# A change to a kernel

A Trainium2 kernel in Tile. Each change is traced through the code before it is run; then its result is given, and at the end why.

## The inputs

From the reference program:

~~~python
D_MODEL = 1024
BATCH = 1
SEQ = 256
DEPTH = 2
N_MEM = 256
D_MIX = D_MODEL
CONV_HEADS = 4
CONV_DIM = D_MIX // 4
CONV_WIDTH = 3
REC_HEADS = 4
REC_DIM = D_MIX // 2
REC_HEAD_DIM = REC_DIM // REC_HEADS
REC_EXPAND = 128
REC_FDIM = REC_HEADS * REC_EXPAND
CHUNK = 64
POOL_DIM = D_MIX - CONV_DIM - REC_DIM
POOL_WINDOWS = (2, 4, 8, 16)
POOL_GROUP = POOL_DIM // len(POOL_WINDOWS)
D_IN = 3 * CONV_DIM + 2 * REC_FDIM + 2 * REC_DIM + POOL_DIM
CA_HEADS = 4
CA_HEAD_DIM = D_MODEL // CA_HEADS
D_FF = 2816
ALPHA = (2.0 * DEPTH) ** 0.25
BETA = (8.0 * DEPTH) ** -0.25
LN_EPS = 1e-5
RMS_EPS = 1e-6
HEAD_DIM = 64
ROPE_THETA = 10000.0
EPS = 1e-6
Q_BLOCK = 128
A_HEADS = 4
MOBA_BLOCK = 256
MOBA_TOPK = 3
B_HEADS = 8
B_KV_HEADS = 2
WINDOW = 128
C_HEADS = 4
C_HALF = HEAD_DIM // 2
N_BRANCH = 3
CONV_W = 3
A_W = A_HEADS * HEAD_DIM
B_QW = B_HEADS * HEAD_DIM
B_KVW = B_KV_HEADS * HEAD_DIM
C_W = C_HEADS * HEAD_DIM
IN_COLS = sum(IN_SIZES)
_drawn_inputs = setup_inputs
def setup_inputs(seed=0):
    out = dict(first_inputs(seed))
    for name, value in second_inputs(seed + 1).items():
        if name != "x":
            out[name + "_2"] = value
    return out
def setup_inputs(seed=0):
    import zlib
    import numpy as np
    out = dict(_drawn_inputs(seed))
    spreads = {}
    factors = {'rec_norm_g': 8.0,
     'pool_scale': 8.0,
     'attn_norm_2': 2.759,
     'qn_a_2': 8.0,
     'kn_a_2': 8.0,
     'qn_b_2': 8.0,
     'kn_b_2': 8.0,
     'sinks_2': 5.985,
     'qn_c_2': 6.21,
     'kn_c_2': 5.924,
     'lam_k1_2': 6.246,
     'subln_2': 4.83,
     'mlp_norm_2': 3.692,
     'conv_b_2': 6.39}
    for name, (base, spread) in spreads.items():
        noise = np.random.default_rng([zlib.crc32(name.encode()), seed]).standard_normal(out[name].shape)
        drawn = base * np.exp(spread * noise) if base else spread * noise
        out[name] = __import__('jax').numpy.asarray(drawn.astype(out[name].dtype))
    for name, factor in factors.items():
        out[name] = (out[name] * factor).astype(out[name].dtype)
    return out
~~~

## The kernel

This version passes the check below. Parts that the changes do not touch are left out, as marked.

~~~python
from contextlib import ExitStack
import numpy as np
import concourse.bass as bass
import concourse.tile as tile
from concourse import mybir
from concourse.masks import make_identity
F32 = mybir.dt.float32
F32R = mybir.dt.float32r
U8 = mybir.dt.uint8
AF = mybir.ActivationFunctionType
OP = mybir.AluOpType
AX = mybir.AxisListType
PSUM = bass.MemoryType.PSUM
D = 1024
DEPTH = 2
DFF = 2816
NC_FF = DFF // 256
ALPHA = (2.0 * DEPTH) ** 0.25
POOL_WINDOWS = (2, 4, 8, 16)
FFN_DEPTH, MLP_DEPTH = 3, 4
LEVELS = (1, 2, 4, 8, 16)
NEG = -1.0e30
LAM_INIT = [0.8 - 0.6 * float(np.exp(-0.3 * i)) for i in range(DEPTH)]
MIX_ORDER = (0, 1, 6, 7, 2, 3, 4, 5)
def _slabs(w, kts=None):
    k, n = w.shape
    kts = list(range(k // 128)) if kts is None else list(kts)
    t = w.reshape(k // 128, 128, n // 512, 512)[kts]
    t = t.reshape(len(kts) // 2, 2, 128, n // 512, 512).transpose(3, 0, 2, 1, 4)
    return t.reshape(-1, 128, 1024)
def _slabs256(w):
    return w.reshape(2, 4, 128, 256).transpose(0, 2, 1, 3).reshape(2, 128, 1024)
def _ffn_order(depth):
    order = [("G", c) for c in range(depth)]
    for c in range(NC_FF):
        order.append(("D", c))
        if c + depth < NC_FF:
            order.append(("G", c + depth))
    return order
def _ffn_slabs(gate, up, down, depth):
    k = gate.shape[0]
    both = np.concatenate([gate.reshape(k, NC_FF, 1, 256), up.reshape(k, NC_FF, 1, 256)], axis=2)
    g = _slabs(both.reshape(k, NC_FF * 512)).reshape(NC_FF, 4, 128, 1024)
    d = down.reshape(NC_FF, 2, 128, 1024)
    return np.concatenate([(g if kind == "G" else d)[c] for kind, c in _ffn_order(depth)], axis=0)
def _qb_perm():
    cols = []
    for j in range(4):
        for h in (j, 4 + j):
            cols.extend(range(64 * h, 64 * h + 64))
    return np.array(cols)
# ... lines 52 to 86 left out
    def cols(v):
        return np.swapaxes(v.reshape(DEPTH, -1, 128), 1, 2)
# ... lines 89 to 101 left out
    def sw(v):
        h = v.shape[1] // 2
        return np.concatenate([v[:, h:], v[:, :h]], axis=1)
# ... lines 105 to 129 left out
    def rope(dim):
        inv = 1.0 / (f(10000.0) ** (np.arange(0, dim, 2, dtype=f) / f(dim)))
        ang = np.arange(256, dtype=f)[:, None] * inv.astype(f)[None, :]
        c, s = np.cos(ang).astype(f), np.sin(ang).astype(f)
        return np.concatenate([c, c], axis=1), np.concatenate([-s, s], axis=1)
# ... lines 135 to 140 left out
class Chain:
    def __init__(self, kern, gen):
        self.k, self.gen, self.ready, self.done = kern, gen, kern.t, False
    def step(self):
        k = self.k
# ... lines 146 to 148 left out
        except StopIteration:
            d, self.done = None, True
        if d is None or self.done:
            self.ready = max(k.mark, k.t)
        elif isinstance(d, At):
            self.ready = max(d, k.t)
        elif isinstance(d, float):
            self.ready = k.t + d
        else:
            self.ready = max(k.t, k.when[d.tensor.name])
        k.mark = outer
class Seg:
    def __init__(self, units, deps=None, post=None):
        self.units, self.deps, self.post = units, deps, post
class Engine:
    def __init__(self, kern, key, eng):
        self.k, self.key, self.eng = kern, key, eng
    def __getattr__(self, name):
        fn = getattr(self.eng, name)
        def call(*args, **kw):
            r = fn(*args, **kw)
            self.k.issued(self.key, name, [a for a in list(args) + list(kw.values()) if hasattr(a, "tensor")],
                          kw.get("accum_out") is not None)
            return r
        return call
class Engines:
    def __init__(self, kern, nc):
        self.tensor = Engine(kern, "pe", nc.tensor)
        self.scalar = Engine(kern, "act", nc.scalar)
        self.vector = Engine(kern, "dve", nc.vector)
        self.gpsimd = Engine(kern, "pool", nc.gpsimd)
        self.sync = Engine(kern, "sp", nc.sync)
class Kernel:
    LAG = 3
    RAW = 4
    SLACK = 0.6
    SLOTS = 42
    LATENCY = {"pe": 0.25, "act": 0.25, "dve": 0.2, "pool": 0.25}
    def __init__(self, ctx, tc, ins, out, nblocks, debug=None):
        self.tc, self.ins, self.out = tc, ins, out
        self.raw_nc = tc.nc
        self.nc = Engines(self, tc.nc)
        self.debug = debug
        self.nblocks = nblocks
        self.small = ctx.enter_context(tc.tile_pool(name="small", bufs=1))
        self.big = ctx.enter_context(tc.tile_pool(name="big", bufs=self.SLOTS))
        self.mid = ctx.enter_context(tc.tile_pool(name="mid", bufs=12))
        self.banks = ctx.enter_context(tc.tile_pool(name="banks", bufs=8, space=PSUM))
        ctx.enter_context(tc.manual_schedule())
        self.mark = 0.0
        self.free = dict.fromkeys(("pe", "act", "dve", "pool", "sp", "dma"), 0.0)
        self.when = {}
        self.read = {}
        self.by = {}
        self.psum = set()
        self.chains = []
        self.raw = {}
        self.blk = {}
        self.uses = {}
        self.nload = 0
        self.nprep = 0
        self.live = 0
        self.ring = 12
        self.nblk = 0
        self.used = 0
        self.half = ([], [])
        self.pos = [0, 0]
        self.ends = []
        self.todo = None
    def b4(self, name, dtype=F32):
        return self.big.tile([128, 1024], dtype, tag="b", name=name)
    def k2(self, name, dtype=F32):
        return self.mid.tile([128, 512], dtype, tag="m", name=name)
    def tiny(self, shape, name, bufs=2, dtype=F32, tag=None):
        return self.small.tile(shape, dtype, tag=tag or name, name=name, bufs=bufs)
    def bank(self, name):
        t = self.banks.tile([128, 512], F32, tag="p", name=name)
        self.psum.add(t.tensor.name)
        return t
    @property
    def t(self):
        return self.free["pe"]
    @t.setter
    def t(self, v):
        self.free["pe"] = v
    def issued(self, key, name, aps, accum):
        names = [a.tensor.name for a in aps]
        start = self.free[key]
        if name == "dma_start":
            start = max(self.free["dma"], self.t, self.when.get(names[1], 0.0))
            size = 4e-6 * float(np.prod(aps[0].shape))
            self.free["dma"] = start + size / 0.33
            end = start + 2.0 + size / 0.33
            self.when[names[0]] = end
            return
        for n in names:
            if self.by.get(n) != key:
                start = max(start, self.when.get(n, 0.0))
        start = max(start, self.read.get(names[0], 0.0))
        size = max(int(np.prod(a.shape[1:])) for a in aps)
        ptr = sum(1 for a in aps[1:] if int(np.prod(a.shape[1:])) == 1) if size > 1 else 0
        if key == "pe":
            n = int(np.prod(aps[2].shape[1:])) if name == "matmul" else 256
            if name == "matmul" and aps[1].dtype == F32:
                n *= 4
            dur = 0.0026 + n / 2400.0
        elif key == "act":
            dur = (size + 80) / 1200.0 + 0.093 * (ptr + accum)
        elif key == "dve":
            fast = name in ("tensor_scalar", "tensor_copy") and names[1] not in self.psum
            cyc = size * (0.5 if fast else 8.0 if name == "reciprocal" else 1.0)
            dur = (cyc + 68 + 62 * ptr) / 960.0
        else:
            dur = 0.3 + 0.165 * size
        end = start + dur
        self.free[key] = end
        for n in names[1:]:
            self.read[n] = max(end, self.read.get(n, 0.0))
        end += self.LATENCY[key]
        self.when[names[0]] = max(end, self.when.get(names[0], 0.0))
        self.by[names[0]] = key
        self.mark = max(self.mark, end)
    def load_more(self, most=None):
        while self.nload < min(self.nblocks, most or self.nprep + self.RAW):
            n = self.nload
            self.raw[n] = self.b4("raw")
            self.nc.sync.dma_start(self.raw[n], self.ins["w_stream"][n])
            self.nload += 1
    def prep_one(self):
# ... lines 278 to 281 left out
        raw = self.raw.pop(n)
        for e in ("act", "dve"):
            self.free[e] = max(self.free[e], self.t - 1.0)
        mark = self.mark
        nc.scalar.activation(hi, raw, AF.Copy)
# ... lines 287 to 292 left out
    def prep_more(self):
        while self.nprep < self.nblocks and self.live < self.ring:
            spare = self.nprep - self.used
            if spare >= 5 and self.free["dve"] > self.t + 0.3:
                break
            self.prep_one()
    def take(self, k):
        b = list(range(self.nblk, self.nblk + k))
        self.nblk += k
        return b
    def spawn(self, gen):
        c = Chain(self, gen)
        self.chains.append(c)
        return c
    def pump(self, slack=0.0):
        again, any_ = True, False
        while again:
            again = False
            for c in list(self.chains):
                while not c.done and c.ready + slack <= self.t:
                    c.step()
                    again = any_ = True
                if c.done and c in self.chains:
                    self.chains.remove(c)
        self.prep_more()
        return any_
    def idle(self, until=None):
        nxt = [c.ready for c in self.chains]
        if until is not None:
            nxt.append(until)
        assert nxt, ("nothing left to wait for", self.pos, self.live, self.ring, self.nprep, self.nblocks)
        self.t = max(self.t + 0.01, min(nxt))
        self.pump()
    def finish(self, c):
        while not c.done:
            self.idle()
    def run(self, hf, seg):
# ... lines 330 to 333 left out
        for i, (b, off, n, xf, out, start, stop) in enumerate(seg.units):
            while b not in self.blk:
                self.prep_one()
            self.used = max(self.used, b + 1)
            hi, lo = self.blk[b]
            xh, xl = xf()
            o = out()
            nc.tensor.matmul(o, xh, hi[:, off:off + n], start=start, stop=False)
            nc.tensor.matmul(o, xl, hi[:, off:off + n], start=False, stop=False)
            nc.tensor.matmul(o, xh, lo[:, off:off + n], start=False, stop=stop)
            if last[b] == i:
                self.uses[b] = self.uses.get(b, 0) + 1
                if self.uses[b] == 2:
                    del self.blk[b]
                    self.live -= 1
            if seg.post and i == len(seg.units) - 1:
                seg.post()
            self.pump(self.SLACK)
    def target(self):
        left = self.ends[self.pos[0]] - self.pos[0]
        return self.LAG if left <= self.LAG else 1
    def phase(self, a, b, free=False):
        assert len(a) == len(b)
        end = len(self.half[0]) + len(a)
        if free:
            end += 99
        self.ends.extend([end] * len(a))
        self.half[0].extend(a)
        self.half[1].extend(b)
    def peek(self, hf):
        while self.pos[hf] >= len(self.half[hf]):
            if self.todo is None or hf == 1:
                return None
            if next(self.todo, None) is None:
                self.todo = None
        return self.half[hf][self.pos[hf]]
    def startable(self, hf, seg):
# ... lines 371 to 376 left out
        if b1 >= self.nprep and self.live + b1 + 1 - self.nprep > self.ring:
            return None
        while b0 >= self.nprep:
            self.prep_one()
        end = max(end, self.when[self.blk[b0][1].tensor.name])
# ... lines 382 to 384 left out
    def main(self, program):
        self.todo = program
        while True:
            self.pump(self.SLACK)
            a, b = self.peek(0), self.peek(1)
            if a is None and b is None:
# ... lines 391 to 413 left out
            def out(cell=cell):
                if "p" not in cell:
                    cell["p"] = self.bank("lin")
                return cell["p"]
# ... lines 418 to 423 left out
    def transposes(self, src, n, k=None):
        tp = self.bank("tp")
        for j in range(n):
            self.nc.tensor.transpose(tp[:, 128 * j:128 * j + 128], src(j), self.ident)
        return tp
    def split(self, xt, j0, ps, n):
        nc = self.nc
        xh = xt[:, 0, j0:j0 + n, :].rearrange("p a b -> p (a b)")
        xl = xt[:, 1, j0:j0 + n, :].rearrange("p a b -> p (a b)")
        nc.scalar.activation(xh, ps, AF.Copy)
        nc.vector.tensor_tensor(xl, ps, xh.bitcast(F32), OP.subtract)
    def split_scaled(self, xt, j0, ps, g, n):
        nc = self.nc
        y = self.k2("ys")[:, 0:128 * n]
        v = lambda a: a.rearrange("p (a b) -> p a b", a=n)
        nc.vector.tensor_tensor(v(y), v(ps), g[:, :, None].to_broadcast([128, n, 128]), OP.mult)
        xh = xt[:, 0, j0:j0 + n, :].rearrange("p a b -> p (a b)")
        xl = xt[:, 1, j0:j0 + n, :].rearrange("p a b -> p (a b)")
        nc.scalar.activation(xh, y, AF.Copy)
        nc.vector.tensor_tensor(xl, y, xh.bitcast(F32), OP.subtract)
    def new_xt(self, name):
        return [self.b4(name, F32R).rearrange("p (s k t) -> p s k t", s=2, k=4) for _ in range(2)]
    @staticmethod
    def xget(xt):
        return lambda k: (xt()[k // 4][:, 0, k % 4, :], xt()[k // 4][:, 1, k % 4, :])
    def rsqrt(self, v, n):
        self.nc.gpsimd.tensor_tensor(v, v, self.neghalf[:, :n], OP.pow)
    def to_xt(self, src, xt, q):
        tp = self.transposes(lambda j: src[:, 512 * q + 128 * j:512 * q + 128 * j + 128], 4)
        self.split(xt[q], 0, tp, 4)
    def setup(self):
        nc, ins, sm = self.nc, self.ins, self.small
# ... lines 456 to 460 left out
        self.ident = sm.tile([128, 128], F32, name="ident")
        make_identity(nc, self.ident)
        self.neghalf = sm.tile([128, 16], F32, name="neghalf")
        nc.vector.memset(self.neghalf, -0.5)
        def const(key, shape, dtype=F32):
            t = sm.tile(shape, dtype, name=key)
            nc.gpsimd.dma_start(t, ins[key])
            return t
# ... lines 469 to 471 left out
        for hf in range(2):
# ... lines 473 to 480 left out
    def consts1(self):
# ... lines 482 to 490 left out
        for l in range(DEPTH):
            c = self.small.tile([128, 12], F32, name=f"cols1{l}")
            self.nc.sync.dma_start(c, ins["cols1"][l])
            self.cols1.append(c)
        rl = self.small.tile([128, DEPTH, 4], F32, name="reclb")
# ... lines 496 to 500 left out
    def lower_bound(self, rl):
        nc = self.nc
        t = self.small.tile([128, 6, 4], F32, name="lbt")
# ... lines 504 to 516 left out
    def load_gb(self, idx):
        g, b = self.b4("lng"), self.b4("lnb")
        src = self.ins["ln_gb"]
        for t, j in ((g, 0), (b, 1)):
            self.nc.sync.dma_start(t, bass.AP(tensor=src.tensor, offset=src.offset + (2 * idx + j) * D,
                                                ap=[[0, 128], [1, D]]))
        return g, b
    def layer_norm(self, hf, banks, scale, gb, cols=None):
# ... lines 525 to 551 left out
    def feed(self, hf, src, m, cols=None):
        nc = self.nc
        xt = self.xt[hf] = self.new_xt("x")
        def out(j):
            tp = self.transposes(lambda i: src[:, 512 * j + 128 * i:512 * j + 128 * i + 128], 4)
            if cols is None:
                self.split(xt[j], 0, tp, 4)
            else:
                self.split_scaled(xt[j], 0, tp, cols[:, 4 * j:4 * j + 4], 4)
        def rest():
            yield m[1]
            out(1)
            if cols is not None:
                rs = self.rs[hf] = self.tiny([128, 1], "rs", 4)
                nc.scalar.activation(self.b4("sqx"), src, AF.Square, accum_out=rs)
                nc.vector.tensor_scalar(rs, rs, 1.0 / D, 1e-6, OP.mult, OP.add)
                self.rsqrt(rs, 1)
# ... lines 569 to 571 left out
    def then(self, hf, gen):
        self.next[hf] = [None, None]
        self.next[hf][0] = self.spawn(gen)
    def hidden(self, hf, ps, hts):
        nc = self.nc
        g = self.k2("hid")
        sg, hid = g[:, 0:256], g[:, 256:512]
        nc.scalar.activation(sg, ps[:, 0:256], AF.Silu)
        nc.vector.tensor_tensor(hid, sg, ps[:, 256:512], OP.mult)
        yield None
        tp = self.transposes(lambda j: hid[:, 128 * j:128 * j + 128], 2)
        ht = self.k2("ht", F32R).rearrange("p (s k t) -> p s k t", s=2, k=2)
        self.split(ht, 0, tp[:, 0:256], 2)
        hts.append(ht)
# ... lines 586 to 592 left out
        for hf in range(2):
# ... lines 594 to 597 left out
            def acc(j, accs=accs):
                if j not in accs:
                    accs[j] = self.bank("down")
                return accs[j]
# ... lines 602 to 605 left out
                    def out(cell=cell):
                        if "p" not in cell:
                            cell["p"] = self.bank("gu")
                        return cell["p"]
# ... lines 610 to 620 left out
                            def post(hf=hf, c=c, cell=cell, hc=hc, hts=hts):
                                hts[c] = []
                                hc[c] = self.spawn(hidden(hf, cell.pop("p"), hts[c], c))
# ... lines 624 to 635 left out
                        def post(hf=hf, accs=accs):
                            finish(hf, [accs.pop(0), accs.pop(1)])
# ... lines 638 to 641 left out
    def ready(self, hf):
        return self.next[hf][:1]
    def ready2(self, hf):
        return self.next[hf]
    def on_x(self, hf):
        return [lambda: self.ready(hf), lambda: self.ready2(hf)]
    def ffn(self, idx, cols=None):
        gb = self.load_gb(idx)
        def finish(hf, banks):
            self.then(hf, self.layer_norm(hf, banks, 2.0, gb, cols))
        yield from self.ffn_phase(lambda hf, ps, hts, c: self.hidden(hf, ps, hts), finish, FFN_DEPTH)
# ... lines 653 to 688 left out
        def done_out(hf):
            def f(c, ps):
                banks[hf].append(ps)
                if c == 1:
                    self.then(hf, self.layer_norm(hf, banks[hf], 1.0, gb))
            return f
        def deps(hf):
            return [lambda: [chains.get(("c", hf))], lambda: [chains.get(("r", hf))]]
# ... lines 697 to 699 left out
    def load_pool(self, l):
        self.wpool = self.tiny([64, 4, 128], "wpool", 1, tag="sh2")
        self.nc.gpsimd.dma_start(self.wpool, self.ins["pool_w"][l])
    def new_mix(self, hf):
        if self.mix[hf] is None:
            self.mix[hf] = self.new_xt("mix")
        return self.mix[hf]
    def scores(self, hf, l, zfq):
        nc = self.nc
        def v4(t, o):
            return t[:, o:o + 512].rearrange("p (h t) -> p h t", h=4)
# ... lines 711 to 724 left out
        S = v4(sa, 0)
        nc.vector.memset(sa[:, :512], 0.0)
        q, k = v4(qk, 0), v4(qk, 512)
        def product(out, m=None):
            for j in range(4):
                nc.tensor.matmul(out[:, 128 * j:128 * j + 128], k[:, j, :], q[:, j, :], start=True, stop=True)
        def keep(ps, lev):
            mk = self.levels[:, 128 * lev:128 * lev + 128][:, None, :].to_broadcast([128, 4, 128])
            nc.vector.copy_predicated(S, mk, ps.rearrange("p (h t) -> p h t", h=4))
# ... lines 734 to 737 left out
        at = At(self.mark)
# ... lines 739 to 778 left out
    def recur(self, hf, l, chains, vg):
        nc = self.nc
        yield from self.wait(chains, [("s", hf)])
        yield vg[hf]
        r = self.rec[hf]
        S = r["S"]
# ... lines 785 to 790 left out
        on = self.b4("on")
# ... lines 792 to 863 left out
        def mem_in(mh):
            mt[mh] = self.new_xt("memt")
            yield tok[mh]
            for q in range(2):
                self.to_xt(tok[mh], mt[mh], q)
        mc = [self.spawn(mem_in(mh)) for mh in range(2)]
        def k_chain(mh, c, kt):
            yield kt
            tp = self.transposes(lambda j: kt[:, 128 * j:128 * j + 128], 4)
            if self.kT[c] is None:
                self.kT[c] = self.b4("kT").rearrange("p (a s) -> p a s", a=4)
            nc.scalar.activation(self.kT[c][:, :, 128 * mh:128 * mh + 128],
                                 tp.rearrange("p (a s) -> p a s", a=4), AF.Copy)
        def done_k(mh):
            def f(c, ps):
                kt = self.b4("ktok")
                nc.scalar.activation(kt[:, :512], ps, AF.Copy)
                kch[mh, c] = self.spawn(k_chain(mh, c, kt))
            return f
        def done_v(mh, c):
            def f(_, ps):
                if c == 0:
                    self.v[mh] = self.b4("v")
                nc.scalar.activation(self.v[mh][:, 512 * c:512 * c + 512], ps, AF.Copy)
                self.vch.add((mh, c))
            return f
# ... lines 890 to 894 left out
        def more_v(c):
            bl = self.take(4)
            self.phase(*[self.linear(self.xget(lambda mh=mh: mt[mh]), 1, bl, done_v(mh, c)) for mh in range(2)])
# ... lines 898 to 900 left out
    def cross(self, l):
# ... lines 902 to 905 left out
        def attend(hf, c, qt):
# ... lines 907 to 920 left out
            nc.vector.tensor_reduce(mx[:, 0:2], ps.rearrange("p (e s) -> p e s", e=2), axis=AX.X, op=OP.max)
            nc.vector.tensor_scalar(mx[:, 2:4], mx[:, 0:2], -1.0 / 16, None, OP.mult)
            p = self.b4("cap")
            for e in range(2):
                s = slice(256 * e, 256 * e + 256)
                nc.scalar.activation(p[:, s], ps[:, s], AF.Exp, bias=mx[:, 2 + e:3 + e], scale=1.0 / 16,
                                     accum_out=mx[:, 4 + e:5 + e])
            nc.vector.reciprocal(mx[:, 4:6], mx[:, 4:6])
            for e in range(2):
                s = slice(256 * e, 256 * e + 256)
                nc.vector.tensor_scalar(p[:, s], p[:, s], mx[:, 4 + e:5 + e], None, OP.mult)
            yield None
            tp = self.transposes(lambda j: p[:, 128 * j:128 * j + 128], 4)
            pT = p[:, 512:]
            nc.scalar.activation(pT, tp, AF.Copy)
            yield None
            while not {(0, c), (1, c)} <= self.vch:
                yield 0.3
            ps = self.bank("po")
# ... lines 940 to 950 left out
        def done_q(hf):
            def f(c, ps):
                qt = self.b4("qt")
                nc.scalar.activation(qt[:, :512], ps, AF.Copy)
                ch[hf, c] = self.spawn(attend(hf, c, qt))
            return f
        bl = self.take(8)
        self.phase(*[self.linear(self.xget(lambda hf=hf: self.xt[hf]), 2, bl, done_q(hf),
                                 self.on_x(hf)) for hf in range(2)])
        yield True
        self.more_v(1)
        yield True
        gb = self.load_gb(4 * l + 2)
        bl = self.take(8)
        banks = [[], []]
        def done_o(hf):
            def f(c, ps):
                banks[hf].append(ps)
                if c == 1:
                    self.then(hf, self.layer_norm(hf, banks[hf], 1.0, gb))
            return f
        self.phase(*[self.linear(self.xget(lambda hf=hf: self.ot[hf]), 2, bl, done_o(hf),
                                 [lambda hf=hf, c=c: [ch.get((hf, c))] for c in range(2)]) for hf in range(2)])
        yield True
    def consts2(self):
        nc, ins = self.nc, self.ins
        self.amask = self.const("amask", [128, 256])
        self.rope = []
        for hf in range(2):
            t = self.tiny([128, 192], f"rope{hf}", 2, tag="sh4")
            nc.gpsimd.dma_start(t, ins["rope"][hf])
            self.rope.append(t)
        self.cols2 = []
        for l in range(DEPTH):
            t = self.small.tile([128, 17], F32, name=f"cols2{l}")
            nc.gpsimd.dma_start(t, ins["cols2"][l])
            self.cols2.append(t)
    def consts2_layer(self, l):
        nc, ins = self.nc, self.ins
        self.conv2 = self.tiny([128, NC_FF * 16], "conv2", bufs=2)
        nc.gpsimd.dma_start(self.conv2, ins["conv2"][l])
        rows = self.tiny([128, 776], "rows2", 1, tag="sh1")
        src = ins["rows2"]
        nc.gpsimd.dma_start(rows, bass.AP(tensor=src.tensor, offset=src.offset + l * 776, ap=[[0, 128], [1, 776]]))
        self.rows2 = rows
        self.tab = {}
        tabs = {k: self.tiny([128, 2, 2, 2, w], f"tab{k}", 1, tag=tag)
                for k, w, tag in (("a", 64, "sh2"), ("b", 64, "sh3"), ("c", 32, "sh5"))}
        for hf in range(2):
# ... lines 1000 to 1007 left out
        o = 640
        self.sinks = rows[:, o:o + 8]
        lt = self.tiny([128, 2, 32], "lamt", bufs=1)
        lq = rows[:, o + 8:o + 72].rearrange("p (a d) -> p a d", a=2)
        lk = rows[:, o + 72:o + 136].rearrange("p (a d) -> p a d", a=2)
        nc.vector.tensor_tensor(lt, lq, lk, OP.mult)
        ls = self.tiny([128, 3], "lams", bufs=1)
        nc.vector.tensor_reduce(ls[:, 0:2], lt, axis=AX.X, op=OP.add)
        nc.scalar.activation(ls[:, 0:2], ls[:, 0:2], AF.Exp)
        nc.vector.tensor_tensor(ls[:, 2:3], ls[:, 1:2], ls[:, 0:1], OP.subtract)
        nc.vector.tensor_scalar(ls[:, 2:3], ls[:, 2:3], LAM_INIT[l], None, OP.subtract)
        self.neglam = ls[:, 2:3]
        sg = self.tiny([128, 1], "sublng", bufs=1)
        nc.vector.tensor_scalar(sg, self.cols2[l][:, 16:17], 1.0 - LAM_INIT[l], None, OP.mult)
        self.subg = sg
    def residual(self, hf, banks, cols, scale=None):
# ... lines 1024 to 1035 left out
        if cols is None:
            nc.sync.dma_start(self.out[128 * hf:128 * hf + 128, :], x)
            return
        yield from self.feed(hf, x, m, cols)
    def head_norm_rope(self, hf, ps, nh, w, tabs, out):
        nc = self.nc
        n = nh * w
        tmp = self.b4("rt")
        sq, t = tmp[:, :n], tmp[:, 512:512 + n]
        ss = self.tiny([128, 16], "hss")
        nc.scalar.activation(sq, ps, AF.Square, scale=self.rs[hf])
        nc.vector.tensor_reduce(ss[:, :nh], sq.rearrange("p (h d) -> p h d", h=nh), axis=AX.X, op=OP.add)
        nc.vector.tensor_scalar(ss[:, :nh], ss[:, :nh], 1.0 / w, 1e-6, OP.mult, OP.add)
        self.rsqrt(ss[:, :nh], nh)
        yield None
        nc.vector.tensor_scalar(ss[:, :nh], ss[:, :nh], self.rs[hf], None, OP.mult)
        v = lambda a: a.rearrange("p (h d) -> p h d", h=nh)
        nc.vector.tensor_tensor(v(t), v(ps), ss[:, :nh, None].to_broadcast([128, nh, w]), OP.mult)
        hw = w // 2
        for (h0, h1, tb) in tabs:
            m = h1 - h0
            tt, sw, oo = v(t)[:, h0:h1], v(sq)[:, h0:h1], v(out)[:, h0:h1]
            cb = tb[:, 0, :][:, None, :].to_broadcast([128, m, w])
            sb = tb[:, 1, :][:, None, :].to_broadcast([128, m, w])
            nc.vector.tensor_tensor(oo, tt, cb, OP.mult)
            nc.vector.tensor_tensor(sw[:, :, :hw], tt[:, :, hw:], sb[:, :, :hw], OP.mult)
            nc.vector.tensor_tensor(sw[:, :, hw:], tt[:, :, :hw], sb[:, :, hw:], OP.mult)
            nc.vector.tensor_tensor(oo, oo, sw, OP.add)
    def mixer2(self, l):
        nc = self.nc
        self.qk2 = [{}, {}]
        self.v2 = [None, None]
        self.hrs = [None, None]
        self.gate = [[None] * 3 for _ in range(2)]
        self.yt = [None, None]
        ch = {}
        def tab(kind, hf, qk):
            return self.tab[kind, hf][:, :, qk, :]
        def qk_chain(hf, ps, nh, w, tabs, key, kb=False):
            o = self.b4("qkr")
            n = nh * w
            yield from self.head_norm_rope(hf, ps, nh, w, tabs, o[:, :n])
            yield None
            tp = self.transposes(lambda j: o[:, 128 * j:128 * j + 128], n // 128)
            tl, o0 = {"a": (0, 0), "qb": (0, 512), "c": (1, 0), "kb": (1, 512)}[key]
            if tl not in self.qk2[hf]:
                self.qk2[hf][tl] = self.b4("qkT")
            dst = self.qk2[hf][tl][:, o0:o0 + n]
            nc.scalar.activation(dst, tp[:, :n], AF.Copy)
            self.qk2[hf][key] = dst
        def done(hf):
            def f(c, ps):
                if c == 5:
                    self.hrs[hf] = self.tiny([128, 1], "hrs", 4)
                    nc.vector.tensor_scalar(self.hrs[hf], self.rs[hf], 0.5, None, OP.mult)
                if c == 0:
                    ch["qa", hf] = self.spawn(qk_chain(hf, ps, 8, 64, [(0, 4, tab("a", hf, 0)), (4, 8, tab("a", hf, 1))], "a"))
                elif c == 1:
                    self.v2[hf] = self.b4("v2")
                    nc.scalar.activation(self.v2[hf][:, 0:256], ps[:, 0:256], AF.Copy, scale=self.rs[hf])
                    nc.scalar.activation(self.v2[hf][:, 256:384], ps[:, 384:512], AF.Copy, scale=self.rs[hf])
# ... lines 1097 to 1116 left out
        for hf in range(2):
# ... lines 1118 to 1121 left out
            def out(cell=cell):
                if "p" not in cell:
                    cell["p"] = self.bank("lin")
                return cell["p"][:, 0:256]
# ... lines 1126 to 1130 left out
        self.phase(*both)
        yield True
        wb = self.take(8)
        self.mg = [None, None]
        mch = {}
        self.mt2 = [None, None]
        def merge_chain(hf):
            yield self.mg[hf]
            self.mt2[hf] = self.new_xt("mt2")
            for q in range(2):
                self.to_xt(self.mg[hf], self.mt2[hf], q)
        both = []
        for hf in range(2):
            segs = []
            yf = self.xget(lambda hf=hf: self.yt[hf])
            for n in range(2):
                cell = {}
                def out(br, cell=cell):
                    if br not in cell:
                        cell[br] = self.bank("br")
                    return cell[br]
# ... lines 1152 to 1166 left out
                def deps(br, hf=hf):
                    return [ch.get((b, hf)) for b in br]
                def mk(k, br, k0, k1, n=n, yf=yf, out=out):
                    return (wb[4 * n + k // 2], 512 * (k % 2), 512, lambda k=k: yf(k),
                            lambda br=br: out(br), k == k0, k == k1)
# ... lines 1172 to 1175 left out
        self.phase(*both)
        yield True
        bl = self.take(8)
        banks = [[], []]
        def done_out(hf):
            def f(c, ps):
                banks[hf].append(ps)
                if c == 1:
                    self.then(hf, self.residual(hf, banks[hf], self.cols2[l][:, 8:16], 0.5))
            return f
        self.phase(*[self.linear(self.xget(lambda hf=hf: self.mt2[hf]), 2, bl, done_out(hf),
                                 [lambda hf=hf: [mch.get(hf)]] * 2) for hf in range(2)])
        yield True
    def new_yt(self, hf):
        if self.yt[hf] is None:
            self.yt[hf] = self.new_xt("yt")
        return self.yt[hf]
    def wait(self, ch, keys):
        while not all(k in ch and ch[k].done and ch[k].ready <= self.t for k in keys):
            yield 0.3
    def group_scores(self, hf, heads, q, k, window):
        nc = self.nc
        nk = 128 * (hf + 1)
        ps = self.bank("as")
        for i, (r0, nr, qc, kc) in enumerate(heads):
            for kh in range(hf + 1):
                nc.tensor.matmul(ps[:, nk * i + 128 * kh:nk * i + 128 * kh + 128],
                                 q[r0:r0 + nr, qc:qc + 128], k[kh][r0:r0 + nr, kc:kc + 128],
                                 start=True, stop=True)
        n = len(heads)
        p3 = ps[:, :n * nk].rearrange("p (h s) -> p h s", h=n)
        own = p3[:, :, 128 * hf:128 * hf + 128]
        nc.vector.tensor_tensor(own, own, self.amask[:, 0:128][:, None, :].to_broadcast([128, n, 128]), OP.add)
        if window and hf:
            pv = p3[:, :, 0:128]
            nc.vector.tensor_tensor(pv, pv, self.amask[:, 128:256][:, None, :].to_broadcast([128, n, 128]), OP.add)
        return p3
    def pv(self, hf, p3, n, w, vcol):
        nc = self.nc
        nk = hf + 1
        tiles = [(i, kh) for i in range(n) for kh in range(nk)]
        pT = self.b4("pT")
        for g in range(0, len(tiles), 4):
            grp = tiles[g:g + 4]
            tp = self.transposes(lambda j: p3[:, grp[j][0], 128 * grp[j][1]:128 * grp[j][1] + 128], len(grp))
            nc.scalar.activation(pT[:, 128 * g:128 * (g + len(grp))], tp[:, :128 * len(grp)], AF.Copy)
        yield None
        ps = self.bank("pvo")
        for x, (i, kh) in enumerate(tiles):
            nc.tensor.matmul(ps[:, w * i:w * i + w], pT[:, 128 * x:128 * x + 128],
                             self.v2[kh][:, vcol(i):vcol(i) + w], start=(kh == 0), stop=(kh == nk - 1))
        self.po = ps
    def y_out(self, hf, on, kt0, n, g=None):
        yield None
        tp = self.transposes(lambda j: on[:, 128 * j:128 * j + 128], n)
        yt = self.new_yt(hf)
        if g is None:
            self.split(yt[kt0 // 4], kt0 % 4, tp[:, 0:128 * n], n)
        else:
            self.split_scaled(yt[kt0 // 4], kt0 % 4, tp[:, 0:128 * n], g, n)
    def softmax_group(self, p3, n, nk, scale, sink=None, norm=True):
        nc = self.nc
        p = self.b4("pe")
        pv = p[:, :n * nk].rearrange("p (h s) -> p h s", h=n)
        mx = self.tiny([128, 24], "amx", bufs=4)
        m, nm, sm, sk = mx[:, 0:n], mx[:, 4:4 + n], mx[:, 8:8 + n], mx[:, 12:12 + n]
        nc.vector.tensor_reduce(m, p3, axis=AX.X, op=OP.max)
        if sink is None:
            nc.vector.tensor_scalar(nm, m, -scale, None, OP.mult)
        else:
            nc.vector.scalar_tensor_tensor(m, m, scale, sink, OP.mult, OP.max)
            nc.vector.tensor_scalar(nm, m, -1.0, None, OP.mult)
            nc.vector.tensor_tensor(sk, sink, m, OP.subtract)
            nc.scalar.activation(sk, sk, AF.Exp)
        for i in range(n):
            nc.scalar.activation(pv[:, i, :], p3[:, i, :], AF.Exp, bias=nm[:, i:i + 1], scale=scale,
                                 accum_out=sm[:, i:i + 1])
        if sink is not None:
            nc.vector.tensor_tensor(sm, sm, sk, OP.add)
        nc.vector.reciprocal(sm, sm)
        return pv, sm
    def head_out(self, on, po, slots, sm):
        n, st = len(slots), slots[1] - slots[0] if len(slots) > 1 else 1
        o = on.rearrange("p (h d) -> p h d", d=64)[:, slots[0]:slots[-1] + 1:st]
        self.nc.vector.tensor_tensor(o, po[:, :64 * n].rearrange("p (h d) -> p h d", h=n),
                                     sm[:, :, None].to_broadcast([128, n, 64]), OP.mult)
    def attn_a(self, hf, ch):
        yield from self.wait(ch, [("qa", 0), ("qa", hf)])
        nk = 128 * (hf + 1)
        q = self.qk2[hf][0]
        ks = [self.qk2[j][0] for j in range(hf + 1)]
        on = self.k2("aon")[:, 0:256]
        for b in range(2):
            p3 = self.group_scores(hf, [(64 * b, 64, 128 * t, 256 + 128 * t) for t in range(2)], q, ks, False)
            pv, sm = self.softmax_group(p3, 2, nk, 0.125)
            yield None
            yield from self.pv(hf, pv, 2, 64, lambda i: 64 * (2 * i + b))
            self.head_out(on, self.po, [b, 2 + b], sm)
        yield from self.y_out(hf, on, 4, 2)
    def attn_b(self, hf, ch):
        yield from self.wait(ch, [("kb", 0), ("kb", hf), ("qb", hf)])
        nk = 128 * (hf + 1)
        q = self.qk2[hf][0][:, 512:]
        ks = [self.qk2[j][1][:, 512:640] for j in range(hf + 1)]
        on = self.k2("bon")
        n = 4 if hf == 0 else 2
        for t0 in range(0, 4, n):
            for b in range(2):
                p3 = self.group_scores(hf, [(64 * b, 64, 128 * t, 0) for t in range(t0, t0 + n)], q, ks, True)
                pv, sm = self.softmax_group(p3, n, nk, 0.125, self.sinks[:, 4 * b + t0:4 * b + t0 + n])
                yield None
                yield from self.pv(hf, pv, n, 64, lambda i: 256 + 64 * b)
                self.head_out(on, self.po, [2 * t + b for t in range(t0, t0 + n)], sm)
        yield from self.y_out(hf, on, 0, 4)
    def attn_c(self, hf, ch):
        nc = self.nc
        yield from self.wait(ch, [("qc", 0), ("qc", hf)])
        nk = 128 * (hf + 1)
        q = self.qk2[hf][1]
        ks = [self.qk2[j][1] for j in range(hf + 1)]
        on = self.k2("con")[:, 0:256]
        for h in range(4):
            p3 = self.group_scores(hf, [(32 * h, 32, 128 * t, 256 + 128 * t) for t in range(2)], q, ks, False)
            pv, sm = self.softmax_group(p3, 2, nk, 32 ** -0.5)
            nc.vector.tensor_scalar(sm[:, 1:2], sm[:, 1:2], self.neglam, None, OP.mult)
            nc.vector.tensor_scalar(pv[:, 0, :], pv[:, 0, :], sm[:, 0:1], None, OP.mult)
            nc.vector.scalar_tensor_tensor(pv[:, 0, :], pv[:, 1, :], sm[:, 1:2], pv[:, 0, :], OP.mult, OP.add)
            yield None
            yield from self.pv(hf, pv, 1, 64, lambda i: 384 + 64 * h)
            nc.scalar.activation(on[:, 64 * h:64 * h + 64], self.po[:, :64], AF.Copy)
        v = on.rearrange("p (h d) -> p h d", h=4)
        sq = self.k2("csq")[:, 0:256].rearrange("p (h d) -> p h d", h=4)
        ss = self.tiny([128, 4], "css")
        nc.vector.tensor_tensor(sq, v, v, OP.mult)
        nc.vector.tensor_reduce(ss, sq, axis=AX.X, op=OP.add)
        nc.vector.tensor_scalar(ss, ss, 1.0 / 64, 1e-6, OP.mult, OP.add)
        self.rsqrt(ss, 4)
        nc.vector.tensor_tensor(v, v, ss[:, :, None].to_broadcast([128, 4, 64]), OP.mult)
        yield from self.y_out(hf, on, 6, 2, self.subg)
    def mlp(self, l, last):
        nc = self.nc
        edge = {}
        cv = self.conv2.rearrange("p (c j k) -> p c j k", c=NC_FF, j=4)
        def hidden(hf, ps, hts, c):
            u = self.b4("u")
            nc.scalar.activation(u[:, :512], ps, AF.Copy, scale=self.rs[hf])
            yield u
            while hf == 1 and c not in edge:
                yield 0.3
            tp = self.transposes(lambda j: u[:, 128 * j:128 * j + 128], 4)
# ... lines 1326 to 1334 left out
            if hf == 0:
                e = self.tiny([128, 4, 2], "edge", bufs=6)
                nc.vector.tensor_copy(e, t4[:, :, 126:128])
                edge[c] = e
            else:
                e = edge.pop(c)
                x = self.tiny([128, 4, 3], "edgx", bufs=2)
                nc.vector.tensor_tensor(x[:, :, 0:2], e, w[:, :, 0:1].to_broadcast([128, 4, 2]), OP.mult)
                nc.vector.tensor_tensor(x[:, :, 2], e[:, :, 1], w[:, :, 1], OP.mult)
# ... lines 1344 to 1346 left out
            s = self.k2("ms")[:, 0:256].rearrange("p (j t) -> p j t", j=2)
            nc.scalar.activation(s, y[:, 0:2, :], AF.Silu)
            nc.vector.tensor_tensor(s, s, y[:, 2:4, :], OP.mult)
            yield None
# ... lines 1351 to 1354 left out
        def finish(hf, banks):
            self.then(hf, self.residual(hf, banks, None if last else self.cols2[l + 1][:, 0:8]))
        yield from self.ffn_phase(hidden, finish, MLP_DEPTH)
    def build(self):
        self.setup()
        self.spawn(self.consts1())
        self.main(self.program())
        for hf in range(2):
            self.finish(self.next[hf][0])
    def program(self):
        for l in range(DEPTH):
            self.ring = 12
            yield from self.ffn(4 * l)
            self.ring = 11
            yield from self.mixer(l)
            yield from self.cross(l)
            self.ring = 12
            if l < DEPTH - 1:
                yield from self.ffn(4 * l + 3)
        self.consts2()
        self.consts2_layer(0)
        yield from self.ffn(4 * DEPTH - 1, self.cols2[0][:, 0:8])
        for l in range(DEPTH):
            self.ring = 9
            yield from self.mixer2(l)
            self.ring = 12
            yield from self.mlp(l, l == DEPTH - 1)
            if l + 1 < DEPTH:
                self.consts2_layer(l + 1)
def _body(tc, ins, out, nblocks, debug=None):
    with ExitStack() as ctx:
        Kernel(ctx, tc, ins, out, nblocks, debug).build()
def kernel(**inputs):
    import concourse.bacc as _bacc
    from concourse.bass_utils import run_bass_kernel_spmd as _run
    arrays = _pack({k: np.asarray(v) for k, v in inputs.items()})
    nc = _bacc.Bacc("TRN2", target_bir_lowering=False, num_devices=1)
    ins = {k: nc.dram_tensor(f"in_{k}_dram", a.shape, mybir.dt.from_np(a.dtype), kind="ExternalInput").ap()
           for k, a in arrays.items()}
    out = nc.dram_tensor("out_0_dram", (256, D), F32, kind="ExternalOutput").ap()
    with tile.TileContext(nc) as tc:
        _body(tc, ins, out, arrays["w_stream"].shape[0])
    r = _run(nc, [{f"in_{k}_dram": a for k, a in arrays.items()}], core_ids=[0])
    return r.results[0]["out_0_dram"].reshape(1, 256, D)
~~~

## The check

Each version is built for the chip and then run in the instruction-level simulator with its race detector on. The run must end, and the outputs must be finite and agree with the reference within bounds. A version can fail by a data race, a semaphore race, a deadlock, NaN or inf, wrong values, a read of memory that it has not written, or a refusal by the build. The simulator fills memory that was never written with NaN and refuses most reads of bytes that still belong to an earlier tile. Tile gives a tile its slot at its first write; tiles of one tag take their slots in the order in which the code first writes them, while other ready work may be reordered; a deadlock over slots is found when the kernel is built.

## Change 1, to the kernel above

~~~diff
--- before.py
+++ after.py
@@ -1247,9 +1247,11 @@
             nc.vector.tensor_scalar(nm, m, -1.0, None, OP.mult)
             nc.vector.tensor_tensor(sk, sink, m, OP.subtract)
             nc.scalar.activation(sk, sk, AF.Exp)
+        yield None
         for i in range(n):
             nc.scalar.activation(pv[:, i, :], p3[:, i, :], AF.Exp, bias=nm[:, i:i + 1], scale=scale,
                                  accum_out=sm[:, i:i + 1])
+        yield None
         if sink is not None:
             nc.vector.tensor_tensor(sm, sm, sk, OP.add)
         nc.vector.reciprocal(sm, sm)
@@ -1267,7 +1269,7 @@
         on = self.k2("aon")[:, 0:256]
         for b in range(2):
             p3 = self.group_scores(hf, [(64 * b, 64, 128 * t, 256 + 128 * t) for t in range(2)], q, ks, False)
-            pv, sm = self.softmax_group(p3, 2, nk, 0.125)
+            pv, sm = yield from self.softmax_group(p3, 2, nk, 0.125)
             yield None
             yield from self.pv(hf, pv, 2, 64, lambda i: 64 * (2 * i + b))
             self.head_out(on, self.po, [b, 2 + b], sm)
@@ -1282,7 +1284,7 @@
         for t0 in range(0, 4, n):
             for b in range(2):
                 p3 = self.group_scores(hf, [(64 * b, 64, 128 * t, 0) for t in range(t0, t0 + n)], q, ks, True)
-                pv, sm = self.softmax_group(p3, n, nk, 0.125, self.sinks[:, 4 * b + t0:4 * b + t0 + n])
+                pv, sm = yield from self.softmax_group(p3, n, nk, 0.125, self.sinks[:, 4 * b + t0:4 * b + t0 + n])
                 yield None
                 yield from self.pv(hf, pv, n, 64, lambda i: 256 + 64 * b)
                 self.head_out(on, self.po, [2 * t + b for t in range(t0, t0 + n)], sm)
@@ -1296,7 +1298,7 @@
         on = self.k2("con")[:, 0:256]
         for h in range(4):
             p3 = self.group_scores(hf, [(32 * h, 32, 128 * t, 256 + 128 * t) for t in range(2)], q, ks, False)
-            pv, sm = self.softmax_group(p3, 2, nk, 32 ** -0.5)
+            pv, sm = yield from self.softmax_group(p3, 2, nk, 32 ** -0.5)
             nc.vector.tensor_scalar(sm[:, 1:2], sm[:, 1:2], self.neglam, None, OP.mult)
             nc.vector.tensor_scalar(pv[:, 0, :], pv[:, 0, :], sm[:, 0:1], None, OP.mult)
             nc.vector.scalar_tensor_tensor(pv[:, 0, :], pv[:, 1, :], sm[:, 1:2], pv[:, 0, :], OP.mult, OP.add)
~~~

### Trace

1. The diff, hunk by hunk.
- Hunk 1: `softmax_group` gains `yield None` before and after the Exp loop and becomes a generator. It touches `pe` (tag "b", 42 slots), `mx` (tag "amx", 4 slots) and `p3` (bank "as", tag "p", 8 slots).
- Hunks 2 to 4: `attn_a`, `attn_b` and `attn_c` call it with `yield from`.
- No instruction, operand, shape or explicit semaphore is added. Only the trace order changes.

2. Does the return value arrive? `return pv, sm` in a generator becomes the value of `yield from`, and the three printed callers are converted. `attend` has its own inline softmax. In `step`, `d is None` sets `ready = max(k.mark, k.t)`, so `pump` runs other chains and `run` issues matmuls at each yield.

3. Is shared Python state overwritten across the new yields? `self.po` is set at the end of `pv` and read by `head_out` or the Copy with no yield between, as before. `p`, `mx`, `p3` and `sink` are local to the generator. `self.neglam` is read after the return. It is replaced only in `consts2_layer(l + 1)`, which follows `mlp`, after the merge has consumed `yt`. The closures over `b` and `h` belong to each chain's own frame.

4. Can a read precede its writer? Within a chain the order stays: reduce to `m`, write `nm`, Exp writes `pv` and `sm`, reciprocal. Tile tracks these through each tile's accesses, and each chain has its own `mx`, `pe` and bank. Two live PSUM tiles never share a bank, so the foreign matmuls between the yields write other banks.

5. Is the first-write order disturbed? `p = self.b4("pe")` is called before the first yield and first written after it. The slot is given at first write, so this tile takes its "b" slot later than before and its release point is unchanged.

6. Tag "amx". `mx` is written at `tensor_reduce(m, ...)`. In `attn_a` and `attn_b` it is last read in `head_out`, after two yields before the change and four after it. In `attn_c` the last read is the `scalar_tensor_tensor` with `sm[:, 1:2]`. Before the change that came with no yield, so C never held a slot while suspended. Now C holds one across two yields.
- Possible holders rise from four (A0, A1, B0, B1) to six, against `bufs=4`.
- Under `manual_schedule`, a fifth `tensor_reduce` enters the VectorE queue. The Trainium skill, page "PSUM — Partial Sum Buffer", states that this queue is strict FIFO.
- Every holder's last read is a VectorE instruction traced later, so it would sit behind the blocked reduce. That is a cycle if five chains are inside this window together.

7. How many chains overlap? Groups per chain are A 2, B0 2 (n=4), B1 4 (n=2) and C 4. The gates are `wait` on "qa", on "kb"/"qb", and on "qc". In `done`, c==0 gives "qa", c==1 gives V and c==5 is already a gate column, so all q/k columns come within the first few column groups. `target` returns 1 in mid-phase, which keeps the halves about one segment apart. One segment is 4 units × 3 matmuls × 0.22 µs ≈ 2.6 µs. A group with four yields passes through several ScalarE and VectorE stages, a few µs each group. A starts at least one segment ahead of B and C and has only two groups. B0, B1, C0 and C1 overlapping gives four, which fits. A fifth needs A1 still running.

8. Tag "p". The "as" bank is written in `group_scores` and last read by the Exp loop. Before the change no yield lay between them, so the bank was never held in suspension. It is now held across the first yield, one bank per chain, until the Exp. `pvo` and `tp` are still consumed without a yield in `pv`. Other suspended holders include the "lin" bank of each half and `ps` in `head_norm_rope` across its yield. With four chains: 4 + 2 + up to 2 = 8, and a transient `tp` makes 9. A TensorE write waiting for a slot deadlocks only if no holder's readers are already traced. A holder's Exp is traced later but runs on ScalarE. It blocks once a ScalarE Copy of the stalled `tp` precedes it, which `pv` and `qk_chain` both issue. All chains being at the first yield together is possible but not shown.

9. The spawn points and gate handling in `done` and `mixer2`, and `main`, are left out, so the overlap cannot be counted exactly.

10. Weighing. Races, unwritten reads and wrong values are closed by steps 2 to 5. The remaining risk is a slot deadlock at build, on "amx" or "p". Both need a peak overlap that the printed lines allow but do not force, since A leads and is short. The riskiest access is `tensor_reduce(m, ...)` taking an "amx" slot. It is covered by `bufs=4` while at most four chains overlap. The forecast is a narrow pass, with deadlock as the alternative.

Verdict before the run: it passes the check (chance of passing: 57 in 100).

### Result

The version deadlocked.

~~~text
DeadlockException: Deadlock detected!
Tile amx_10800 (needed by I-10801, InstTensorReduce from kernel.py::169) is waiting for a slot of tag 'amx' (without tag= or offset=, a tile's tag is its name) of pool 'small' (bufs=4); all of that tag's slots are held by amx_10511, amx_10553, amx_10647, amx_10683.
If the tiles on a line above must be live at the same time, raise bufs= for their tag or give some of them another tag.
  line 1397, in kernel: with tile.TileContext(nc) as tc:
~~~

## Trying a fix

Step 6 found it: `amx_10800`, first written by `InstTensorReduce` I-10801, needs a fifth slot while `amx_10511`, `amx_10553`, `amx_10647` and `amx_10683` hold `bufs=4`. A repair must give each of the six chains its own slot; columns 16 to 23 of each tile are unused.

~~~diff
--- before.py
+++ after.py
@@ -1238,5 +1238,5 @@
         p = self.b4("pe")
         pv = p[:, :n * nk].rearrange("p (h s) -> p h s", h=n)
-        mx = self.tiny([128, 24], "amx", bufs=4)
+        mx = self.tiny([128, 16], "amx", bufs=6)
         m, nm, sm, sk = mx[:, 0:n], mx[:, 4:4 + n], mx[:, 8:8 + n], mx[:, 12:12 + n]
         nc.vector.tensor_reduce(m, p3, axis=AX.X, op=OP.max)
~~~

Each chain finishes with its `mx` before its next group writes one, so six slots cover A, B and C on both halves. The largest slice ends at column 16, and six tiles of 64 bytes take the same 384 bytes as four of 96. The open risk is tag "p": six suspended "as" banks plus two "lin" banks would fill all eight and leave none for a `tp`. That needs a peak which the printed lines allow without forcing. Chance of passing: 64 in 100.

The patched version deadlocked.

~~~text
DeadlockException: Deadlock detected!
Tile gate_15011 (needed by I-15012, InstActivation from kernel.py::169) is waiting for a slot of tag 'b' of pool 'big' (bufs=42); all of that tag's slots are held by gate_14537, gate_14619, gate_14780, gate_14846, h_9784, h_9912, pe_14917, pe_14953, qkT_13993, qkT_14099, qkT_14154, raw_14878, raw_14928, raw_14970, raw_14986, v2_13864, v2_14018, wh_14714, wh_14741, wh_14771, wh_14805, wh_14823, wh_14874, wh_14924, wh_14966, wh_14982, wl_14715, wl_14742, wl_14772, wl_14806, wl_14824, wl_14875, wl_14925, wl_14967, wl_14983, x_13674, x_13675, x_13786, x_13787, yt_14283, yt_14284, yt_14566.
If the tiles on a line above must be live at the same time, raise bufs= for their tag or give some of them another tag.
  line 1397, in kernel: with tile.TileContext(nc) as tc:
~~~

### A second try, on top of the first

The "amx" fault is gone; a second one that it hid now shows in tag "b". `gate_15011`, the fifth gate, finds 42 slots held: 18 `wh` and `wl`, four `raw`, four `x`, four gates, three `qkT`, three `yt`, two each of `h`, `v2` and `pe`. The new yields keep attention chains alive while gates fill, so `pe`, `qkT` and `v2` remain beside the gates; a ScalarE gate write blocks the ScalarE work traced behind it, likely theirs. A repair must leave room for the sixth gate, the fourth `yt` and the chains' `pe` and `pT`. "b" already takes 168 KiB per partition, so weights must yield: ring 7 and two `raw` take 16 slots in place of 22 during `mixer2`; `mlp` restores four.

~~~diff
--- before.py
+++ after.py
@@ -1378,7 +1378,9 @@
         yield from self.ffn(4 * DEPTH - 1, self.cols2[0][:, 0:8])
         for l in range(DEPTH):
-            self.ring = 9
+            self.ring = 7
+            self.RAW = 2
             yield from self.mixer2(l)
             self.ring = 12
+            self.RAW = 4
             yield from self.mlp(l, l == DEPTH - 1)
             if l + 1 < DEPTH:
~~~

Weights then hold 16 slots; four `x`, two `h`, six gates, three `qkT`, two `v2` and four `yt` make 37, which leaves five for the remaining chains' `pe` and `pT`. A two-block segment still fits a ring of seven, though the halves must run nearly in step. The risks are left-out lines that need a larger ring, and PSUM tag "p", whose "as" banks are still held across a yield. The count favours a pass, with doubt over "p". Chance of passing: 62 in 100.

The patched version passed the check.

The run confirms that "amx" and "b" no longer deadlock; the patched version was not run on a chip, and no run tested `ring` or `RAW` alone. It cures the fault but gives up part of the weight read-ahead. In the first try, "must give each of the six chains its own slot" is too strict: a cap of four on the chains in this window would also break that cycle. In the second, "weights must yield" is not shown. Each `pe` and `pT` uses at most half the columns of its "b" tile, but putting `pT` in the upper half of `p`, as `attend` does, would free none of the 42 slots listed, for no `pT` is among them. The count of 37 takes three `qkT` from the message, while `qk2` makes two per half; a fourth would leave four slots, not five. The ScalarE order is a guess at left-out lines. The printed `self.gate` has places for six gates, but the lines that fill them are left out.

## Why change 1 failed

Two tags decide the case. A slot returns only after its tile's last access, here a read, and a first write that finds no slot deadlocks when the holders' last reads wait behind it.

For `mx`, three kinds × two halves give six possible chains with one live tile each. The Trainium skill, page "PSUM — Partial Sum Buffer", states that the VectorE queue is strict FIFO; under `manual_schedule`, which keeps VectorE in traced order, a reduce that waits for a fifth slot stands in front of the holders' last reads, which are VectorE instructions traced later. The passing kernel was protected only by shorter lifetimes and trace timing: four suspended A/B holders plus one C reduce would already need five.

The second rule is about total demand on tag "b". Its tiles are first written in trace order, so a gate without a slot also stops every later first write of that tag. The original limits (`ring = 9`, `RAW = 4`) allow 22 weight slots. Together with the other tiles that the second try counts, that is 43, before any `pe` or `pT`. The passing kernel, which differs from the first patched version only in the yields and the "amx" line, never had all of them live at once. The added yields stretch attention. The smaller limits restore room, though no line caps the remaining chains at the slots that are left.

On a chip. The build stops while the instructions are being ordered, so no program exists and nothing reaches a chip.

The trace in hindsight. Step 6 found the first cycle, and step 7 dismissed it: "A starts at least one segment ahead of B and C and has only two groups … A fifth needs A1 still running." That lead was inferred from the `wait` keys and the column order, and "a few µs each group" was never computed for chains that share ScalarE and VectorE. The printed `wait` calls set only earliest starts, and nothing printed caps the chains inside `softmax_group`.

Three corrections apply. In step 7, A0 could be the fifth as well as A1. In step 6, "rise from four" omits C's unsuspended tile, so the old peak could reach five. Step 5's "its release point is unchanged" holds only within the chain's own order: the second new yield lies between the first write of `p` and its last read, so `p` is held across two yields instead of one. Step 5 let the rest of tag "b" go, and step 10 named "amx" or "p" alone. Neither counted how long stretched chains keep `pe`, `qkT` and `v2` beside the gates and weights. The "p" deadlock of step 8 appeared in no run, and the patched version passed with both new yields in place.

To carry over. When a change adds yields in manually scheduled chains, take each tag whose tiles stay live longer, inputs of the chain included, and count against `bufs` all tiles of that tag that can be live or requested at once, those of other code included. If the count exceeds `bufs`, no line caps it, and the holders' last reads can stand behind the waiting write, a timing estimate does not close the risk.
